# A change to a kernel

A Trainium2 kernel in Tile for eight cores. Each change is traced through the code before it is run; then its result is given, and at the end why.

## The reference

~~~python
import math
import jax, jax.numpy as jnp
from jax import lax
import numpy as np
D_MODEL = 1024
BATCH = 1
SEQ = 256
DEPTH = 1
DEC_BATCH = 1
DEC_SEQ = 2048
PAST_LEN = 128
EPS = 1e-6
POOL_WINDOWS = (2, 4, 8, 16)
POOL_GROUPS = len(POOL_WINDOWS)
POOL_WIDTH = D_MODEL
POOL_GDIM = POOL_WIDTH // POOL_GROUPS
FOUR_GROUPS = 4
FOUR_WIDTH = D_MODEL // 2
FOUR_GDIM = FOUR_WIDTH // FOUR_GROUPS
ATTN_HEADS = 4
ATTN_WIDTH = D_MODEL // 2
HEAD_DIM = ATTN_WIDTH // ATTN_HEADS
N_MEM = 256
N_BRANCH = 3
IN_SPLITS = (POOL_WIDTH, POOL_WIDTH, FOUR_WIDTH, FOUR_WIDTH, ATTN_WIDTH, ATTN_WIDTH, N_BRANCH * D_MODEL)
IN_WIDTH = sum(IN_SPLITS)
kernel_name = "gated_pool_fourier_memxattn_encoder"
def rmsnorm(x, g):
    xf = x.astype(jnp.float32)
    r = lax.rsqrt(jnp.mean(xf * xf, axis=-1, keepdims=True) + EPS)
    return (xf * r * g.astype(jnp.float32)).astype(x.dtype)
def split_cols(z):
    offs = np.cumsum(IN_SPLITS)[:-1]
    return jnp.split(z, offs, axis=-1)
def pool_mixer(u, w_grp, scale):
    B, S, _ = u.shape
    ug = u.reshape(B, S, POOL_GROUPS, POOL_GDIM).astype(jnp.float32)
    cs = jnp.concatenate([jnp.zeros((B, 1, POOL_GROUPS, POOL_GDIM), jnp.float32), jnp.cumsum(ug, axis=1)], axis=1)
    t = np.arange(S)
    outs = []
    for g, w in enumerate(POOL_WINDOWS):
        half = w // 2
        lo = np.clip(t - half, 0, S)
        hi = np.clip(t + half, 0, S)
        cnt = jnp.asarray((hi - lo).astype(np.float32))[None, :, None]
        csg = cs[:, :, g]
        win_sum = jnp.take(csg, jnp.asarray(hi), axis=1) - jnp.take(csg, jnp.asarray(lo), axis=1)
        outs.append(win_sum / cnt - ug[:, :, g])
    p = jnp.stack(outs, axis=2).astype(u.dtype)
    y = jnp.einsum('bsgc,gcd->bsgd', p, w_grp).reshape(B, S, POOL_WIDTH)
    return y * scale
def fourier_mixer(u, w_grp):
    B, S, _ = u.shape
    uh = u.reshape(B, S, FOUR_GROUPS, FOUR_GDIM).astype(jnp.float32)
    f = jnp.fft.fftn(uh, axes=(1, 3), norm='ortho').real.astype(u.dtype)
    return jnp.einsum('bsgc,gcd->bsgd', f, w_grp).reshape(B, S, FOUR_WIDTH)
def memory_xattn(q, mem_n, w_kv):
    B, S, _ = q.shape
    kv = mem_n @ w_kv
    k, v = jnp.split(kv, 2, axis=-1)
    qh = q.reshape(B, S, ATTN_HEADS, HEAD_DIM)
    kh = k.reshape(B, N_MEM, ATTN_HEADS, HEAD_DIM)
    vh = v.reshape(B, N_MEM, ATTN_HEADS, HEAD_DIM)
    s = jnp.einsum('bshd,bmhd->bhsm', qh, kh).astype(jnp.float32) * (1.0 / math.sqrt(HEAD_DIM))
    p = jax.nn.softmax(s, axis=-1).astype(vh.dtype)
    o = jnp.einsum('bhsm,bmhd->bshd', p, vh)
    return o.reshape(B, S, ATTN_WIDTH)
def trunk(x, mem, norm_in, norm_mem, w_in, w_pool_grp, pool_scale, w_four_grp, w_kv,
          w_pool_out, w_four_out, w_attn_out, b_gate, w_o, norm_f):
    for l in range(DEPTH):
        xn = rmsnorm(x, norm_in[l])
        mn = rmsnorm(mem, norm_mem[l])
        pv, pg, fv, fg, q, ag, mg = split_cols(xn @ w_in[l])
        ya = (pool_mixer(pv, w_pool_grp[l], pool_scale[l]) * jax.nn.silu(pg)) @ w_pool_out[l]
        yb = (fourier_mixer(fv, w_four_grp[l]) * jax.nn.silu(fg)) @ w_four_out[l]
        yc = (memory_xattn(q, mn, w_kv[l]) * jax.nn.silu(ag)) @ w_attn_out[l]
        ga, gb, gc = jnp.split(jax.nn.sigmoid(mg + b_gate[l]), N_BRANCH, axis=-1)
        merged = ga * ya + gb * yb + gc * yc
        x = x + merged @ w_o[l]
    return rmsnorm(x, norm_f)
def setup_float32(seed: int = 0) -> dict:
    key = jax.random.key(0)
    ks = jax.random.split(key, 20)
    f32 = jnp.float32
    nrm = lambda k, shp, s: jax.random.normal(k, shp, f32) * s
    return {
        'x_prompt': nrm(ks[0], (BATCH, SEQ, D_MODEL), 1.0),
        'x_sample': nrm(ks[1], (DEC_BATCH, DEC_SEQ, D_MODEL), 1.0),
        'mem_prompt': nrm(ks[2], (BATCH, N_MEM, D_MODEL), 1.0),
        'mem_sample': nrm(ks[3], (DEC_BATCH, N_MEM, D_MODEL), 1.0),
        'norm_in': 1.0 + nrm(ks[4], (DEPTH, D_MODEL), 0.05),
        'norm_mem': 1.0 + nrm(ks[5], (DEPTH, D_MODEL), 0.05),
        'w_in': nrm(ks[6], (DEPTH, D_MODEL, IN_WIDTH), D_MODEL ** -0.5),
        'w_pool_grp': nrm(ks[7], (DEPTH, POOL_GROUPS, POOL_GDIM, POOL_GDIM), POOL_GDIM ** -0.5),
        'pool_scale': 1.0 + nrm(ks[8], (DEPTH, POOL_WIDTH), 0.05),
        'w_four_grp': nrm(ks[9], (DEPTH, FOUR_GROUPS, FOUR_GDIM, FOUR_GDIM), FOUR_GDIM ** -0.5),
        'w_kv': nrm(ks[10], (DEPTH, D_MODEL, 2 * ATTN_WIDTH), D_MODEL ** -0.5),
        'w_pool_out': nrm(ks[11], (DEPTH, POOL_WIDTH, D_MODEL), POOL_WIDTH ** -0.5),
        'w_four_out': nrm(ks[12], (DEPTH, FOUR_WIDTH, D_MODEL), FOUR_WIDTH ** -0.5),
        'w_attn_out': nrm(ks[13], (DEPTH, ATTN_WIDTH, D_MODEL), ATTN_WIDTH ** -0.5),
        'b_gate': nrm(ks[14], (DEPTH, N_BRANCH * D_MODEL), 0.1),
        'w_o': nrm(ks[15], (DEPTH, D_MODEL, D_MODEL), D_MODEL ** -0.5),
        'norm_f': 1.0 + nrm(ks[16], (D_MODEL,), 0.05),
    }
def reference_float32(x_prompt, x_sample, mem_prompt, mem_sample, norm_in, norm_mem, w_in, w_pool_grp,
              pool_scale, w_four_grp, w_kv, w_pool_out, w_four_out, w_attn_out, b_gate, w_o, norm_f):
    y_prompt = trunk(x_prompt, mem_prompt, norm_in, norm_mem, w_in, w_pool_grp, pool_scale, w_four_grp,
                     w_kv, w_pool_out, w_four_out, w_attn_out, b_gate, w_o, norm_f)
    y_sample = trunk(x_sample, mem_sample, norm_in, norm_mem, w_in, w_pool_grp, pool_scale, w_four_grp,
                     w_kv, w_pool_out, w_four_out, w_attn_out, b_gate, w_o, norm_f)
    return (y_prompt, y_sample)
_drawn_inputs = setup_float32
def setup_float32(seed=0):
    import zlib
    import numpy as np
    out = dict(_drawn_inputs(seed))
    spreads = {}
    factors = {'norm_mem': 8.0, 'pool_scale': 4.466, 'b_gate': 4.364}
    for name, (base, spread) in spreads.items():
        noise = np.random.default_rng([zlib.crc32(name.encode()), seed]).standard_normal(out[name].shape)
        drawn = base * np.exp(spread * noise) if base else spread * noise
        out[name] = __import__('jax').numpy.asarray(drawn.astype(out[name].dtype))
    for name, factor in factors.items():
        out[name] = (out[name] * factor).astype(out[name].dtype)
    return out
def setup_inputs():
    return {k: jnp.asarray(v).astype(jnp.bfloat16) for k, v in setup_float32(0).items()}
def reference(**inputs):
    out = reference_float32(**{k: v.astype(jnp.float32) for k, v in inputs.items()})
    return jax.tree.map(lambda v: v.astype(jnp.bfloat16), out)
~~~

## The kernel

This version passes the check below. Parts that the changes do not touch are left out, as marked.

~~~python
from contextlib import ExitStack
import numpy as np
import ml_dtypes
import concourse.bass as bass
from concourse import mybir
from concourse.expressions import smax, smin
from concourse.libnrt import PhysicalAddress, logical_to_physical_core_id
from concourse.replica_groups import get_dma_mask_from_physical
BF = mybir.dt.bfloat16
F32 = mybir.dt.float32
ALU = mybir.AluOpType
ACT = mybir.ActivationFunctionType
AX = mybir.AxisListType
GROUPS = [list(range(8))]
NP_BF = ml_dtypes.bfloat16
EPS = 1e-6
WIN = (2, 4, 8, 16)
CA, CP, CB = 0, 128, 160
NT = 288
def input_shard_spec():
    s = ("core_a", "core_b", "hbm")
    return {"mem_prompt": (None, s, None), "mem_sample": (None, s, None)}
def _bases(r):
    return 64 * r, 960 - 64 * r, 1024 + 64 * r, 1984 - 64 * r
def _selection_tables():
    out = np.zeros((8, 116, 116), np.float32)
    for r in range(8):
        for s, b in enumerate(_bases(r)):
            for h, (first, load) in enumerate(((b - 8, max(b - 8, 0)), (b + 64, min(b + 64, 2040)))):
                for c in range(8):
                    if 0 <= first + c < 2048:
                        out[r, 16 * s + 8 * h + first + c - load, 16 * s + 8 * h + c] = 1
        base = min(max(32 * r - 8, 0), 208)
        for c in range(48):
            t = 32 * r - 8 + c
            if 0 <= t < 256:
                out[r, 64 + t - base, 64 + c] = 1
        if r:
            for row, signs in ((112, (1, 1, 1, 1)), (56, (1, 1, -1, -1)), (24, (1, -1, -1, 1)), (113, (1, -1, 1, -1))):
                out[r, row, 112:116] = signs
        else:
            for row, signs in ((112, (1, 1, 0, 0)), (113, (1, -1, 0, 0)), (114, (0, 0, 1, 1)), (115, (0, 0, 1, -1))):
                out[r, row, 112:116] = signs
    return out.astype(NP_BF)
def _pair_table():
    p = np.arange(128)
    return np.concatenate([(p[:, None] % n == p[None, :] % n).astype(np.float32) for n in (64, 32)], axis=1)
def _dft_tables():
    S = 2048
    sc = 0.5 / np.sqrt(S * 128.0)
    n = (64 * np.arange(8)[:, None, None] + 16 * np.arange(4)[None, None, :] + np.arange(16)[None, :, None]).reshape(128, 4)
    out = np.zeros((8, 128, 4, 260), np.float32)
    alt = np.zeros((8, 1, 66), np.float32)
    for r in range(8):
        f = np.array([64 * r, 960 - 64 * r])
        ev = (f[:, None] + 2 * np.arange(33)).reshape(-1)
        od = (f[:, None] + 2 * np.arange(32) + 1).reshape(-1)
        o = 0
        for fn in (np.cos, np.sin):
            for k in (ev, od):
                out[r, :, :, o:o + len(k)] = fn(2 * np.pi * ((n[..., None] * k) % S) / S) * sc
                o += len(k)
        out[r, 0, 0, 196:260] = np.where(od % 4 == 1, sc, -sc)
        alt[r, 0] = np.where(ev % 4 == 0, sc, -sc)
    SP = 256
# ... lines 66 to 68 left out
    for r in range(8):
        s = 32 * r + np.arange(32)
        for i in range(2):
            tok = (32 * R + 16 * i + q).reshape(-1)
            ang = 2 * np.pi * ((tok[:, None] * s[None, :]) % SP) / SP
            tp[r, :, i, :32] = np.cos(ang) * scp
            tp[r, :, i, 32:] = np.sin(ang) * scp
    return out.astype(NP_BF), alt.astype(NP_BF), tp.astype(NP_BF)
def _channel_table():
    k = np.arange(128)
    ang = 2 * np.pi * ((k[:, None] * k[None, :]) % 128) / 128
    return np.concatenate([np.cos(ang), np.sin(ang)], axis=1).astype(NP_BF)
def _edge_table():
    out = np.zeros((8, 4, 32), np.float32)
    for r in range(8):
        t = np.concatenate([64 * r + np.arange(8), 2040 - 64 * r + np.arange(8), 32 * r + np.arange(8), 32 * r + 24 + np.arange(8)])
        S = np.repeat([2048, 256], 16)
        for g, w in enumerate(WIN):
            out[r, g] = w / (np.minimum(t + w // 2, S) - np.maximum(t - w // 2, 0))
    return out
def kernel(tc, ins, outs):
    nc = tc.nc
    PEe, DV, AC, PO, SY = nc.tensor, nc.vector, nc.scalar, nc.gpsimd, nc.sync
    ORDERED = {mybir.EngineType.PE, mybir.EngineType.Activation, mybir.EngineType.DVE}
# ... lines 93 to 101 left out
    xs_in, xp_in = ins["x_sample"], ins["x_prompt"]
    w_in = ins["w_in"]
    with ExitStack() as es:
# ... lines 105 to 111 left out
        def ps(dt=F32):
            return psp.tile([128, 512 if dt == F32 else 1024], dt, tag="ps", name="ps")
        def wslot():
            return wr.tile([128, 8, 512], BF, tag="w", name="w")
        def wtile(src, nk=8, after=None):
            t = wslot()
            v = t[:] if nk == 8 else t[:].rearrange("p k n -> p (k n)").rearrange("p (k n) -> p k n", k=nk)
            return behind(SY.dma_start(out=v, in_=src.rearrange("(k p) n -> p k n", p=128)), after, v)
        def behind(d, after, v=None):
            if after is not None:
                tc.add_manual_dep(d.ins, after.ins.name, mybir.DependencyInfo(mybir.DependencyClass.Sync, mybir.DependencyReason.DATA),
                                  reason="load behind the exchange")
            return v
        def win(c, after=None):
            return wtile(w_in[0, :, c * 512:(c + 1) * 512], after=after)
        xA = ear.tile([128, 1024], BF, name="xA")
        xB = ear.tile([128, 1024], BF, name="xB")
        xH = ear.tile([116, 1024], BF, name="xH")
        xP = ear.tile([128, 256], BF, name="xP")
        mem = ear.tile([64, 1024], BF, name="mem")
        sel = ear.tile([116, 116], BF, name="sel")
        ident = cst.tile([128, 128], BF, name="ident")
        vrow = ear.tile([48, 128], BF, name="vrow")
        epst = cst.tile([128, 1], F32, name="epst")
        warm = ear.tile([128, 512], BF, name="warm")
        sq0 = cst.tile([128, 1], F32, name="sq0")
        DV.memset(epst[:], EPS)
        DV.memset(warm[:], 0.0)
        eps4 = cst.tile([128, 1], F32, name="eps4")
        DV.memset(eps4[:], 4 * EPS)
        mhalf = cst.tile([128, 1], F32, name="mhalf")
        DV.memset(mhalf[:], -0.5)
        w_pg0 = wslot()
        v_pg0 = w_in[0, :, 1024:1536].rearrange("(k p) n -> p k n", p=128)
        pid = SY.partition_id()
        AC.dma_start(out=w_pg0[:, 0:2, :], in_=v_pg0[:, 0:2, :])
        AC.activation(sq0[:], epst[:], ACT.Sqrt)
        seg = (pid * 64, 960 - pid * 64, 1024 + pid * 64, 1984 - pid * 64)
        for i, b in enumerate(seg):
            SY.dma_start(out=(xA, xB)[i // 2][64 * (i % 2):64 * (i % 2) + 64, :], in_=xs_in[0, bass.ds(b, 64), :])
        for h in range(4):
            SY.dma_start(out=xP[h * 32:h * 32 + 32, :], in_=xp_in[0, bass.ds(pid * 32, 32), h * 256:(h + 1) * 256])
        PO.dma_start(out=vrow[0:8, :], in_=ins["norm_in"][0, :].rearrange("(k p) -> k p", p=128))
        PO.dma_start(out=ident[:], in_=identt[:, :])
        id4 = ident[:].rearrange("p (h q) -> p h q", h=4)
        pr2 = ear.tile([128, 2, 32], F32, name="pr2")
        pr1 = ear.tile([128, 32], F32, name="pr1")
        pr4 = ear.tile([128, 4, 32], F32, name="pr4")
        PO.tensor_tensor(pr2[:], id4[:, 0:2, :], id4[:, 2:4, :], op=ALU.add)
        PO.tensor_tensor(pr1[:], pr2[:, 0, :], pr2[:, 1, :], op=ALU.add)
        PO.tensor_copy(pr4[:], pr1[:].unsqueeze(1).to_broadcast([128, 4, 32]))
        for k in (2, 5):
            SY.dma_start(out=w_pg0[:, k:k + 3, :], in_=v_pg0[:, k:k + 3, :])
        w_pg = [w_pg0, win(3)]
        SY.dma_start(out=xH[64:112, :], in_=xp_in[0, bass.ds(smin(smax(pid * 32 - 8, 0), 208), 48), :])
        for i, b in enumerate(seg):
            SY.dma_start(out=xH[16 * i:16 * i + 8, :], in_=xs_in[0, bass.ds(smax(b - 8, 0) if i == 0 else b - 8, 8), :])
            SY.dma_start(out=xH[16 * i + 8:16 * i + 16, :], in_=xs_in[0, bass.ds(smin(b + 64, 2040) if i == 3 else b + 64, 8), :])
        for i, b in ((112, seg[0]), (113, seg[2])):
            SY.dma_start(out=xH[i:i + 1, :], in_=xs_in[0, bass.ds(b, 1), :])
        for i in (0, 1):
            PO.dma_start(out=xH[114 + i:115 + i, :], in_=xs_in[0, 512 + 1024 * i:513 + 1024 * i, :])
        for nm, a, b in (("norm_mem", 8, 16), ("pool_scale", 16, 24), ("b_gate", 24, 48)):
            PO.dma_start(out=vrow[a:b, :], in_=ins[nm][0, :].rearrange("(k p) -> k p", p=128))
        w_q = win(6)
        SY.dma_start(out=sel[:], in_=selt[bass.ds(pid, 1), :, :].rearrange("o p c -> (o p) c"))
        SY.dma_start(out=mem[0:32, :], in_=ins["mem_prompt"][0, :, :])
        SY.dma_start(out=mem[32:64, :], in_=ins["mem_sample"][0, :, :])
        w_ag = win(7)
        w_k = wtile(ins["w_kv"][0, :, 0:512])
        w_v = wtile(ins["w_kv"][0, :, 512:1024])
        w_fv = win(4)
        edge = ear.tile([128, 4, 32], F32, name="edge")
        SY.dma_start(out=edge[:], in_=edget[bass.ds(pid, 1), :, :].rearrange("o g t -> (o g t)").partition_broadcast(128))
        w_pv = [win(0), win(1)]
        w_fg = win(5)
        w_mg = [win(8)]
        wg = ear.tile([128, 4, 2, 256], BF, name="wg")
        SY.dma_start(out=wg[:], in_=ins["w_pool_grp"][0].rearrange("g (i p) d -> p g i d", p=128))
        wfg = ear.tile([128, 4, 128], BF, name="wfg")
        SY.dma_start(out=wfg[:], in_=ins["w_four_grp"][0].rearrange("g p d -> p g d"))
        chan = ear.tile([128, 256], BF, name="chan")
        DT = ear.tile([128, 4, 260], BF, name="DT")
        AT = ear.tile([1, 66], BF, name="AT")
        TP = ear.tile([128, 2, 64], BF, name="TP")
# ... lines 197 to 203 left out
        def square_sums(src, T, nm, n=512):
            qa, r = (ear.tile([T, 1], F32, name=f"q{i}{nm}") for i in range(2))
            ja = tmp.tile([128, 1024], BF, tag="ja", name="ja", bufs=3)
            if n:
                AC.activation(ja[0:T, 0:n], src[:, 0:n], ACT.Square, scale=1.0 / 32, accum_out=qa[:])
            if n == 1024:
                return qa, None, r
            qb = ear.tile([T, 1], F32, name=f"q2{nm}")
            DV.scalar_tensor_tensor(ja[0:T, n:1024], src[:, n:1024], 1.0 / 1024, src[:, n:1024], op0=ALU.mult, op1=ALU.mult,
# ... lines 213 to 217 left out
        def root(q, T):
            AC.activation(q[2][:], q[0][:], ACT.Sqrt, bias=(epst[0:T, :] if q[1] is None else q[1][:]))
        def pool_root(q, T, nm):
            r = ear.tile([T, 1], F32, name="rp" + nm)
            PO.tensor_scalar(q[0][:], q[0][:], EPS, None, op0=ALU.add)
            PO.tensor_tensor(r[:], q[0][:], mhalf[0:T, :], op=ALU.pow)
            return r
        def scale_rows(src, q):
            DV.reciprocal(q[2][:], q[2][:])
            DV.tensor_scalar(src[:], src[:], q[2][:], None, op0=ALU.mult)
        vec = cst.tile([128, 8], F32, name="vec")
        xt = act.tile([128, 8, NT], BF, name="xt")
        xh = ear.tile([128, 8, 116], BF, name="xh")
        xs = ear.tile([128, 8, 368], BF, name="xs")
        def transposes(src, d, n):
            ts = []
            for h in range(2):
                t = ps()
                for kk in range(4):
                    k = 4 * h + kk
                    PEe.matmul(t[:, kk * n:(kk + 1) * n], lhsT=src[:, k * 128:(k + 1) * 128], rhs=d, start=True, stop=True)
                ts.append(t[:, 0:4 * n].rearrange("p (k c) -> p k c", k=4))
            return ts
# ... lines 241 to 246 left out
        qP = ear.tile([128, 1], F32, name="qP")
        jP = tmp.tile([128, 1024], BF, tag="ja", name="ja", bufs=3)
# ... lines 249 to 251 left out
        first = [ps(), ps(), ps(), ps()]
        R0, RN = CP, NT - CP
        def transpose_rows(src, n, out):
            for k in range(8):
                PEe.matmul(out(k), lhsT=src[:, k * 128:(k + 1) * 128], rhs=ident[:, 0:n], start=True, stop=True)
        def evac(eng, k, m, dst, t, n):
            if eng is AC:
                for i in range(m):
                    AC.activation(dst[:, k + i, :], t[:, i * n:(i + 1) * n], ACT.Copy, scale=vec[:, k + i:k + i + 1])
            else:
                DV.tensor_tensor(dst[:, k:k + m, :], t[:, 0:m * n].rearrange("p (k c) -> p k c", k=m),
                                 vec[:, k:k + m].unsqueeze(2).to_broadcast([128, m, n]), op=ALU.mult)
        def first_tiles(ks, c0, n):
            for k in ks:
                for m, t in enumerate(first):
                    PEe.matmul(t[:, c0:c0 + n], lhsT=w_pg[0][:, k, m * 128:(m + 1) * 128], rhs=xt[:, k, c0:c0 + n], start=k == 0, stop=k == 7)
        transpose_rows(xA, 128, lambda k: tA[k // 4][:, (k % 4) * 128:(k % 4 + 1) * 128])
        sP = ps()
        PEe.matmul(sP[:, 0:1], lhsT=pr4[:].rearrange("p h q -> p (h q)"), rhs=qP[:], start=True, stop=True)
        xtA, xtR = xt[:, :, 0:128], xt[:, :, R0:NT]
        evac(AC, 0, 2, xtA, tA[0], 128)
        root(qB, 128)
        evac(AC, 2, 2, xtA, tA[0][:, 256:512], 128)
        rP = ear.tile([128, 1], F32, name="rP")
        AC.activation(rP[:], sP[:, 0:1], ACT.Sqrt, bias=epst[:])
        evac(DV, 4, 2, xtA, tA[1], 128)
        scale_rows(xB, qB)
        evac(DV, 6, 2, xtA, tA[1][:, 256:512], 128)
        DV.reciprocal(rP[:], rP[:])
        DV.tensor_scalar(xP[:], xP[:], rP[:], None, op0=ALU.mult)
        first_tiles(range(4), 0, 128)
        transpose_rows(xB, 128, lambda k: tR[k // 3][:, (k % 3) * RN + 32:(k % 3 + 1) * RN])
        first_tiles(range(4, 6), 0, 128)
        for k in range(8):
# ... lines 286 to 292 left out
        AC.activation(sq0[:], epst[:], ACT.Tanh)
        def norm_late(src, T, nm):
            r = pool_root(square_sums(src, T, nm, n=1024), T, nm)
            DV.tensor_scalar(src[:], src[:], r[:], None, op0=ALU.mult)
        def halos():
            for h, t in enumerate(transposes(xH, sel[:], 116)):
                DV.tensor_tensor(xh[:, 4 * h:4 * h + 4, :], t, vec[:, 4 * h:4 * h + 4].unsqueeze(2).to_broadcast([128, 4, 116]), op=ALU.mult)
        fp = ear.tile([128, 2, 8, 128], BF, name="fp")
        ft = ear.tile([128, 8, 368], BF, tag="sums", name="sums", bufs=2)
        ft = ft[:].rearrange("p k c -> p (k c)")[:, 0:2016].rearrange("p (i k c) -> p i k c", i=4, k=8)
        def fold_pairs(ops):
            a, b = xt[:, :, CA + 1:CA + 64], xt[:, :, CA + 127:CA + 64:-1]
            c, d = xt[:, :, CB + 1:CB + 64], xt[:, :, CB + 127:CB + 64:-1]
            for i, x, y, op in ((0, a, d, ALU.add), (1, c, b, ALU.add), (2, a, d, ALU.subtract), (3, c, b, ALU.subtract)):
                if i in ops:
                    DV.tensor_tensor(ft[:, i, :, :], x, y, op=op)
        def fold(i, op):
            for q in range(2):
                DV.tensor_tensor(fp[:, i, :, 64 * q + 1:64 * q + 64], ft[:, 2 * q, :, :], ft[:, 2 * q + 1, :, :], op=op)
            DV.tensor_copy(fp[:, i, :, :].rearrange("p k (q t) -> p k q t", q=2)[:, :, :, 0],
                           xh[:, :, 112:116].rearrange("p k (q a) -> p k q a", a=2)[:, :, :, i])
        xsv = xs[:, :, 0:320].rearrange("p k (s c) -> p k s c", s=4)
        def segments(i):
            c0 = (CA, CB)[i]
            DV.tensor_copy(xsv[:, :, 2 * i:2 * i + 2, 8:72], xt[:, :, c0:c0 + 128].rearrange("p k (s c) -> p k s c", s=2))
        def seg_halos():
            hv = xh[:, :, 0:64].rearrange("p k (s h c) -> p k s h c", s=4, h=2)
            for h, c in ((0, 0), (1, 72)):
                DV.tensor_copy(xsv[:, :, :, c:c + 8], hv[:, :, :, h, :])
            DV.tensor_copy(xs[:, :, 320:368], xh[:, :, 64:112])
        fills = [None, None, lambda: (segments(0), segments(1)), lambda: norm_late(xH, 116, "H"), None, lambda: fold_pairs((0, 1)),
                 lambda: (norm_late(mem, 64, "M"), fold_pairs((2, 3))), halos, seg_halos,
                 lambda: fold(0, ALU.add), lambda: fold(1, ALU.subtract)]
        def proj(w, m):
            t = ps()
            for k in range(8):
                PEe.matmul(t[:, 0:NT], lhsT=w[:, k, m * 128:(m + 1) * 128], rhs=xt[:, k, :], start=k == 0, stop=k == 7)
            return t
        def silu2(dst, t):
            th = tmp.tile([128, NT], F32, tag="th", name="th")
            AC.activation(th[:], t[:, 0:NT], ACT.Tanh, scale=0.5)
            DV.scalar_tensor_tensor(dst, th[:], 1.0, t[:, 0:NT], op0=ALU.add, op1=ALU.mult)
        spg = act.tile([128, 8, NT], BF, name="spg")
        for c in range(8):
            silu2(spg[:, c, :], first[c] if c < len(first) else proj(w_pg[c // 4], c % 4))
            if fills[c]:
                fills[c]()
        qT = act.tile([128, 4, NT], BF, name="qT")
        for h in range(4):
            AC.mul(qT[:, h, :], proj(w_q, h)[:, 0:NT], float(128 ** -0.5))
            if h < 3:
                fills[8 + h]()
        Us = ear.tile([128, 2, 512], BF, name="Us")
        Up = ear.tile([32, 512], BF, name="Up")
        pp = act.tile([128, 8, NT], BF, name="pp")
        vecm = cst.tile([128, 48], F32, name="vecm")
        mnT = ear.tile([128, 8, 64], BF, name="mnT")
        Ks = ear.tile([128, 256], BF, name="Ks")
        Vs = ear.tile([64, 512], BF, name="Vs")
        def fourier_u():
            for i in range(2):
                t = ps()
                for k in range(8):
                    PEe.matmul(t[:], lhsT=fp[:, i, k, :], rhs=w_fv[:, k, :], start=k == 0, stop=k == 7)
                last = AC.copy(Us[:, i, :], t[:])
            return last
        def fourier_up():
            t = ps()
            for k in range(8):
                for h in range(4):
                    PEe.matmul(t[h * 32:(h + 1) * 32, 0:128], lhsT=xt[:, k, CP:CP + 32], rhs=w_fv[:, k, h * 128:(h + 1) * 128],
                               start=k == 0, stop=k == 7, tile_position=(0, h * 32))
            for h in range(4):
                AC.copy(Up[:, h * 128:(h + 1) * 128], t[h * 32:(h + 1) * 32, 0:128])
        sums, dw = {-1: xs}, {}
        G = act.tile([128, 8, 3, NT], BF, name="G")
        gv = G[:].rearrange("p j b t -> p (j b t)")
        def window(g):
            a, st = sums[g - 1], max(1, 2 ** g)
            L = 368 - 2 ** (g + 1) + 1
            b = ear.tile([128, 8, 368], BF, tag="sums", name="sums", bufs=2)
            DV.tensor_tensor(b[:, :, 0:L], a[:, :, 0:L], a[:, :, st:st + L], op=ALU.add)
            sums[g] = b
        def scaled(g):
            dw[g] = (gv[:, g * 8 * NT:(g + 1) * 8 * NT].rearrange("p (k t) -> p k t", k=8) if g < 3
                     else ear.tile([128, 8, NT], BF, name="dw3")[:])
            AC.mul(dw[g], xt[:], float(WIN[g]))
        def deviation(g):
            hw, a = WIN[g] // 2, sums[g]
            for e, s0 in enumerate((8, 304, 328, 352)):
                DV.tensor_tensor(a[:, :, s0 - hw:s0 - hw + 8], a[:, :, s0 - hw:s0 - hw + 8],
                                 edge[:, g, 8 * e:8 * e + 8].unsqueeze(1).to_broadcast([128, 8, 8]), op=ALU.mult)
            for c0, s0 in ((CA, 8), (CB, 168)):
                d = dw[g][:, :, c0:c0 + 128].rearrange("p k (s c) -> p k s c", s=2)
                DV.tensor_tensor(d, a[:, :, s0 - hw:s0 - hw + 160].rearrange("p k (s c) -> p k s c", s=2)[:, :, :, 0:64], d, op=ALU.subtract)
            d = dw[g][:, :, CP:CP + 32]
            DV.tensor_tensor(d, a[:, :, 328 - hw:360 - hw], d, op=ALU.subtract)
        def pool(g):
            for i in range(2):
                c = 2 * g + i
                t = ps()
                for k in range(8):
                    PEe.matmul(t[:, 0:NT], lhsT=w_pv[c // 4][:, k, (c % 4) * 128:(c % 4 + 1) * 128], rhs=dw[g][:, k, :], start=k == 0, stop=k == 7)
                AC.mul(pp[:, c, :], t[:, 0:NT], 1.0 / WIN[g])
        def mem_rows():
            vps2 = ps()
            PEe.matmul(vps2[:, 0:48], lhsT=vrow[:], rhs=ident[0:48, 0:48], start=True, stop=True)
            DV.tensor_copy(vecm[:, 8:16], vps2[:, 8:16])
            DV.tensor_scalar(vecm[:, 16:48], vps2[:, 16:48], 0.5, None, op0=ALU.mult)
            t = ps()
            for k in range(8):
                PEe.matmul(t[:, k * 64:(k + 1) * 64], lhsT=mem[:, k * 128:(k + 1) * 128], rhs=ident[0:64, 0:64], start=True, stop=True)
            DV.tensor_tensor(mnT[:], t[:].rearrange("p (k m) -> p k m", k=8),
                             vecm[:, 8:16].unsqueeze(2).to_broadcast([128, 8, 64]), op=ALU.mult)
        def kv():
# ... lines 408 to 417 left out
            for h in range(2):
                last = AC.mul(Vs[:, h * 256:(h + 1) * 256], t[h * 64:(h + 1) * 64, 0:256], 0.5)
            return last
        sag = act.tile([128, 4, NT], BF, name="sag")
        side = [lambda: (mem_rows(), window(0), scaled(0)), lambda: (window(1), scaled(1)), lambda: (deviation(0), scaled(2)), lambda: window(2)]
        for h in range(4):
            silu2(sag[:, h, :], proj(w_ag, h))
            side[h]()
        startup.__exit__(None, None, None)
        Uall = ear.tile([128, 8, 1024], BF, name="Uall")
        Upall = ear.tile([128, 2, 512], BF, name="Upall")
        Kall = ear.tile([128, 8, 256], BF, name="Kall")
        Vall = ear.tile([128, 4, 512], BF, name="Vall")
        with tc.collective(replica_groups=GROUPS, shared_outs=[Uall[:], Upall[:], Kall[:], Vall[:]], sems=4) as cc:
# ... lines 432 to 435 left out
            i3 = cc.remote_dma_broadcast_einops(Vall[:], Vs[:], remote_sem=cc.sems[3], repeat="R (i p) c -> S (R p) i c", sizes={"i": 4})
            fourier_up()
            i1 = cc.remote_dma_broadcast_einops(Upall[:], Up[:], remote_sem=cc.sems[1], repeat="R (i p) c -> S (R p) i c", sizes={"i": 2})
            scaled(3)
            deviation(1)
            window(3)
            deviation(2)
            deviation(3)
            us = fourier_u()
            late.__exit__(None, None, None)
            i0 = cc.remote_dma_broadcast_einops(Uall[:], Us[:].rearrange("p i c -> p (i c)"), remote_sem=cc.sems[0], repeat="R (j p) c -> S (R p) j c", sizes={"j": 8})
            w_mg.append(win(9, after=us))
            behind(SY.dma_start(out=DT[:], in_=dftt[bass.ds(pid, 1)].rearrange("o p i s -> (o p) i s")), us)
            behind(SY.dma_start(out=AT[:], in_=altt[bass.ds(pid, 1)].rearrange("o p s -> (o p) s")), us)
            behind(SY.dma_start(out=TP[:], in_=dftpt[bass.ds(pid, 1)].rearrange("o p i s -> (o p) i s")), us)
            behind(SY.dma_start(out=chan[:], in_=chant[:, :]), us)
            w_mg += [win(10 + i, after=us) for i in range(4)]
            for g in range(4):
# ... lines 454 to 458 left out
        sfg = act.tile([128, 4, NT], BF, name="sfg")
        za, zb, zc = spg, sfg, sag
        CW = act.tile([128, 3, 4, 128], BF, name="CW")
        def job_za(c):
            g, d2 = c // 2, c % 2
            t = ps()
            for i in range(2):
                PEe.matmul(t[:, 0:NT], lhsT=wg[:, g, i, d2 * 128:(d2 + 1) * 128], rhs=pp[:, 2 * g + i, :], start=i == 0, stop=i == 1)
            DV.scalar_tensor_tensor(za[:, c, :], t[:, 0:NT], vecm[:, 16 + c:17 + c], spg[:, c, :], op0=ALU.mult, op1=ALU.mult)
        Kv = Kall[:].rearrange("p r (h m) -> p r h m", h=4)
        blocks = ((CA, 128, 2), (CB, 128, 2), (CP, 32, 0))
        PN, PT = {}, {}
        def softmax(t, nh):
            nm = tmp.tile([128, 2], F32, tag="nm", name="nm")
            DV.tensor_reduce(nm[:, 0:nh], t[:, 0:nh * 256].rearrange("p (h m) -> p h m", h=nh), axis=AX.X, op=ALU.max, negate=True)
            pe = tmp.tile([128, 2, 256], BF, tag="pe", name="pe")
            rs = tmp.tile([128, 2], F32, tag="rs", name="rs")
            for hh in range(nh):
                AC.activation(pe[:, hh, :], t[:, hh * 256:(hh + 1) * 256], ACT.Exp, bias=nm[:, hh:hh + 1], accum_out=rs[:, hh:hh + 1])
            DV.reciprocal(rs[:, 0:nh], rs[:, 0:nh])
            for hh in range(nh):
                DV.tensor_scalar(pe[:, hh, :], pe[:, hh, :], rs[:, hh:hh + 1], None, op0=ALU.mult)
            return pe
# ... lines 482 to 494 left out
        def job_t(n):
            nh = 2 if n < 4 else 1
            tt = ps(BF)
            for a in range(2 * nh):
                PEe.transpose(tt[:, a * 128:(a + 1) * 128], PN[n][:, a // 2, (a % 2) * 128:(a % 2 + 1) * 128], ident[:])
            pt = act.tile([128, 2 * nh, 128], BF, name=f"pt{n}")
            AC.copy(pt[:], tt[:, 0:256 * nh].rearrange("p (a t) -> p a t", a=2 * nh))
            PT[n] = pt
        def job_pv(h):
            t = ps()
            for bi, (c0, T, i0) in enumerate(blocks):
                for i in range(2):
                    PEe.matmul(t[:, c0:c0 + T], lhsT=Vall[:, i0 + i, h * 128:(h + 1) * 128], rhs=PT[2 * bi + h // 2][:, (h % 2) * 2 + i, :] if T == 128 else PT[4][:, i, h * 32:(h + 1) * 32],
                               start=i == 0, stop=i == 1)
            DV.tensor_tensor(zc[:, h, :], t[:, 0:NT], sag[:, h, :], op=ALU.mult)
        def job_cw():
            for i in range(2):
                t = ps()
                for g in range(4):
                    PEe.matmul(t[:, g * 128:(g + 1) * 128], lhsT=chan[:, i * 128:(i + 1) * 128], rhs=wfg[:, g, :], start=True, stop=True)
                tv = t[:].rearrange("p (g d) -> p g d", g=4)
                AC.copy(CW[:, i, :, :], tv)
                if i == 1:
                    AC.mul(CW[:, 2, :, :], tv, -1.0)
        Uv = Uall[:].rearrange("p (q i) (a c) -> p q i a c", q=2, a=2)
        PQ = {}
        PARTS = ((0, 0, 0, 66), (0, 1, 66, 64), (1, 0, 130, 66), (1, 1, 196, 64))
        def job_d(g):
# ... lines 523 to 531 left out
            pq = tmp.tile([128, 324], BF, tag="pq", name="pq", bufs=2)
# ... lines 533 to 538 left out
        def job_ch(g):
# ... lines 540 to 544 left out
            q = tmp.tile([128, 130], F32, tag="dq", name="dq", bufs=2)
            v = tmp.tile([128, 2, 128], F32, tag="dv", name="dv", bufs=2)
            AC.copy(q[:], y[:, 130:260])
            yv, qv = (x.rearrange("p (f k) -> p f k", f=2) for x in (y[:, 0:130], q[:]))
            DV.tensor_tensor(v[:, 0, :].rearrange("p (f k) -> p f k", f=2), yv[:, :, 0:64], qv[:, :, 0:64], op=ALU.subtract)
            for f in range(2):
                DV.tensor_tensor(v[:, 1, 64 * f:64 * f + 64], yv[:, 1 - f, 64:0:-1], qv[:, 1 - f, 64:0:-1], op=ALU.add)
            for i, c0 in ((0, CA), (1, CB)):
                DV.tensor_tensor(zb[:, g, c0:c0 + 128], v[:, i, :], sfg[:, g, c0:c0 + 128], op=ALU.mult)
            DV.tensor_tensor(zb[:, g, CP:CP + 32], y[:, 260:292], sfg[:, g, CP:CP + 32], op=ALU.mult)
        def main_g(i):
            br, j = i // 8, i % 8
            t = proj(w_mg[br * 2 + j // 4], j % 4)
            AC.activation(G[:, j, br, :], t[:, 0:NT], ACT.Tanh, scale=0.5, bias=vecm[:, 24 + i:25 + i])
        mains = [lambda h=h: silu2(sfg[:, h, :], proj(w_fg, h)) for h in range(4)]
        mains += [lambda i=i: main_g(i) for i in range(24)]
        Z, S_, T_, V_, D_, C_ = ([(f, i) for i in range(n)] for f, n in
                                 ((job_za, 8), (job_s, 5), (job_t, 5), (job_pv, 4), (job_d, 4), (job_ch, 4)))
        CWJ = [(lambda _: job_cw(), 0)]
        jobs = [[Z[0]], [Z[1]], [Z[2], Z[3]], [S_[0]], [Z[4], S_[1]], [S_[2]], [Z[5], T_[0]], [S_[3]], [T_[1]], [S_[4]], [T_[2]], [T_[3]], CWJ,
                [T_[4]], [V_[0]], [D_[0]], [D_[1]], [C_[0], V_[1]], [D_[2]], [C_[1], V_[2]], [D_[3]], [C_[2], V_[3]], [], [C_[3]],
                [Z[6]], [Z[7]], [], []]
        assert len(jobs) == len(mains)
        for n, m in enumerate(mains):
            m()
            for f, i in jobs[n] if n < len(jobs) else ():
                f(i)
        tc.keep_in_program_order(AC.activation(sq0[:], epst[:], ACT.Sqrt))
# ... lines 573 to 575 left out
        w_fo = wtile(ins["w_four_out"][0], nk=4)
        w_ao = wtile(ins["w_attn_out"][0], nk=4)
        w_o = [wtile(ins["w_o"][0, :, h * 512:(h + 1) * 512]) for h in range(2)]
        units = {"A0": (CA, 64, 2, 0), "A1": (CA + 64, 64, 2, 960), "P": (CP, 32, 4, 0), "B0": (CB, 64, 2, 1024),
                 "B1": (CB + 64, 32, 4, 1984), "B2": (CB + 96, 32, 4, 2016)}
        DOWN = ("A1", "B1", "B2")
        rows = {nm: pid * 32 if nm == "P" else u[3] + pid * (-64 if nm in DOWN else 64) for nm, u in units.items()}
        xr, land = {}, {}
        nf = lat.tile([128, 512], BF, name="nf")
        nfp = lat.tile([128, 256], BF, name="nfp")
        id2 = lat.tile([128, 128], BF, name="id2")
        DV.tensor_scalar(id2[:], ident[:], 2.0, None, op0=ALU.mult)
        pair = lat.tile([128, 256], F32, name="pair")
        SY.dma_start(out=pair[:], in_=pairt[:, :])
        for h in range(2):
            SY.dma_start(out=nf[h * 64:(h + 1) * 64, :], in_=ins["norm_f"][h * 512:(h + 1) * 512].partition_broadcast(64))
        for h in range(4):
            SY.dma_start(out=nfp[h * 32:(h + 1) * 32, :], in_=ins["norm_f"][h * 256:(h + 1) * 256].partition_broadcast(32))
        for nm, (c0, T, nh, u0) in units.items():
            W = 1024 // nh
            src = (xp_in if nm == "P" else xs_in)[0, bass.ds(rows[nm], T), :]
            xr[nm] = lat.tile([128, W], BF, name="xr" + nm)
            for h in range(nh):
                SY.dma_start(out=xr[nm][h * T:(h + 1) * T, :], in_=src[:, h * W:(h + 1) * W])
        mT = lat.tile([128, 8, NT], BF, name="mT")
        for i, nms in enumerate((("A0", "A1"), ("B0", "P", "B1"), ("B2",))):
            lt, p0 = lat.tile([128, 8, 1024], BF, name=f"land{i}"), 0
            for nm in nms:
                land[nm] = lt[p0:p0 + units[nm][1], :, :]
                p0 += units[nm][1]
        out_p, out_s = outs[0], outs[1]
        is0 = pid == 0
        def outproj(c0, T, js, add=DV):
            jn = 2 if T == 64 else 1
            for j in js:
                t = ps()
# ... lines 612 to 622 left out
                t3 = tmp.tile([128, 480], BF, tag="t3", name="t3")
# ... lines 624 to 626 left out
                s = tmp.tile([128, 160], BF, tag="s3", name="s3")
# ... lines 628 to 630 left out
        LATE = ("B0", "B1", "B2")
        OWN = ("B1", "B2")
        def final_mm(nms):
            ts = {nm: ps() for nm in nms}
            for nm in nms:
                if nm not in LATE:
                    continue
                W = 1024 // units[nm][2]
# ... lines 639 to 642 left out
            for ks, ns in steps:
                for nm in ns:
                    c0, T, nh, _ = units[nm]
                    W = 1024 // nh
# ... lines 647 to 651 left out
            for nm in nms:
                W = 1024 // units[nm][2]
                jk = tmp.tile([128, 1024], BF, tag="ja", name="ja", bufs=3)
                qq = lat.tile([128, 1], F32, name="qq" + nm)
                y = ts[nm]
                y = lat.tile([128, 512], F32, tag="y", name="y", bufs=3)
# ... lines 658 to 664 left out
        Y = {}
        def final_norm(nm):
# ... lines 667 to 670 left out
            r = lat.tile([128, 1], F32, name="rf" + nm)
            AC.activation(r[:], t2[:, 0:1], ACT.Sqrt, bias=eps4[:], scale=4.0)
            DV.reciprocal(r[:], r[:])
            o = lat.tile([128, 1024 // nh], BF, name="o" + nm)
# ... lines 675 to 679 left out
        def slot(nm, r):
            return 7 - r if nm in DOWN else r
        def deliver(cc, sent, landed):
            for arm in tc.SwitchCoreId([mybir.EngineType.Pool], n=128):
# ... lines 684 to 686 left out
                if rank:
                    mask = get_dma_mask_from_physical(arm.pa.phys, root.phys)
                    for sem, nm, o in sent:
                        c0, T, nh, u0 = units[nm]
                        W = 1024 // nh
# ... lines 692 to 702 left out
            for sem, nm, o in landed:
# ... lines 704 to 708 left out
                W = 1024 // nh
# ... lines 710 to 718 left out
            def out_(nm):
                return sem[nm], nm, final_norm(nm)
# ... lines 721 to 748 left out
~~~

## The check

Each version is built for the chip and then run in the instruction-level simulator with its race detector on. The run must end, and the outputs must be finite and agree with the reference within bounds. A version can fail by a data race, a semaphore race, a deadlock, NaN or inf, wrong values, a read of memory that it has not written, or a refusal by the build. The simulator fills memory that was never written with NaN and refuses most reads of bytes that still belong to an earlier tile. Tile gives a tile its slot at its first write; tiles of one tag take their slots in the order in which the code first writes them, while other ready work may be reordered; a deadlock over slots is found when the kernel is built.

## Change 1, to the kernel above

~~~diff
--- before.py
+++ after.py
@@ -21,7 +21,8 @@
     s = ("core_a", "core_b", "hbm")
     return {"mem_prompt": (None, s, None), "mem_sample": (None, s, None)}
 def _bases(r):
-    return 64 * r, 960 - 64 * r, 1024 + 64 * r, 1984 - 64 * r
+    return 64 * r, 1024 + 64 * r, 960 - 64 * r, 1984 - 64 * r
+HALO = {(0, 0): 0, (1, 0): 9, (2, 1): 18, (3, 1): 26, (0, 1): 34, (1, 1): 42, (2, 0): 50, (3, 0): 58}
 def _selection_tables():
     out = np.zeros((8, 116, 116), np.float32)
     for r in range(8):
@@ -29,18 +30,19 @@
             for h, (first, load) in enumerate(((b - 8, max(b - 8, 0)), (b + 64, min(b + 64, 2040)))):
                 for c in range(8):
                     if 0 <= first + c < 2048:
-                        out[r, 16 * s + 8 * h + first + c - load, 16 * s + 8 * h + c] = 1
+                        out[r, HALO[s, h] + first + c - load, 16 * s + 8 * h + c] = 1
         base = min(max(32 * r - 8, 0), 208)
         for c in range(48):
             t = 32 * r - 8 + c
             if 0 <= t < 256:
-                out[r, 64 + t - base, 64 + c] = 1
+                out[r, 66 + t - base, 64 + c] = 1
+        n0, n1 = (8 if r else 0), 17
         if r:
-            for row, signs in ((112, (1, 1, 1, 1)), (56, (1, 1, -1, -1)), (24, (1, -1, -1, 1)), (113, (1, -1, 1, -1))):
-                out[r, row, 112:116] = signs
+            terms = ((n0, (1, 1, 1, 1)), (HALO[3, 1], (1, 1, -1, -1)), (HALO[2, 1], (1, -1, -1, 1)), (n1, (1, -1, 1, -1)))
         else:
-            for row, signs in ((112, (1, 1, 0, 0)), (113, (1, -1, 0, 0)), (114, (0, 0, 1, 1)), (115, (0, 0, 1, -1))):
-                out[r, row, 112:116] = signs
+            terms = ((n0, (1, 1, 0, 0)), (n1, (1, -1, 0, 0)), (114, (0, 0, 1, 1)), (115, (0, 0, 1, -1)))
+        for row, signs in terms:
+            out[r, row, 112:116] = signs
     return out.astype(NP_BF)
 def _pair_table():
     p = np.arange(128)
@@ -146,9 +148,9 @@
         pid = SY.partition_id()
         AC.dma_start(out=w_pg0[:, 0:2, :], in_=v_pg0[:, 0:2, :])
         AC.activation(sq0[:], epst[:], ACT.Sqrt)
-        seg = (pid * 64, 960 - pid * 64, 1024 + pid * 64, 1984 - pid * 64)
-        for i, b in enumerate(seg):
-            SY.dma_start(out=(xA, xB)[i // 2][64 * (i % 2):64 * (i % 2) + 64, :], in_=xs_in[0, bass.ds(b, 64), :])
+        xv = xs_in[0].rearrange("(s n) c -> s n c", s=2)
+        SY.dma_start(out=xA[:], in_=xv[:, bass.ds(pid * 64, 64), :])
+        SY.dma_start(out=xB[:], in_=xv[:, bass.ds(960 - pid * 64, 64), :])
         for h in range(4):
             SY.dma_start(out=xP[h * 32:h * 32 + 32, :], in_=xp_in[0, bass.ds(pid * 32, 32), h * 256:(h + 1) * 256])
         PO.dma_start(out=vrow[0:8, :], in_=ins["norm_in"][0, :].rearrange("(k p) -> k p", p=128))
@@ -163,17 +165,15 @@
         for k in (2, 5):
             SY.dma_start(out=w_pg0[:, k:k + 3, :], in_=v_pg0[:, k:k + 3, :])
         w_pg = [w_pg0, win(3)]
-        SY.dma_start(out=xH[64:112, :], in_=xp_in[0, bass.ds(smin(smax(pid * 32 - 8, 0), 208), 48), :])
-        for i, b in enumerate(seg):
-            SY.dma_start(out=xH[16 * i:16 * i + 8, :], in_=xs_in[0, bass.ds(smax(b - 8, 0) if i == 0 else b - 8, 8), :])
-            SY.dma_start(out=xH[16 * i + 8:16 * i + 16, :], in_=xs_in[0, bass.ds(smin(b + 64, 2040) if i == 3 else b + 64, 8), :])
-        for i, b in ((112, seg[0]), (113, seg[2])):
-            SY.dma_start(out=xH[i:i + 1, :], in_=xs_in[0, bass.ds(b, 1), :])
-        for i in (0, 1):
-            PO.dma_start(out=xH[114 + i:115 + i, :], in_=xs_in[0, 512 + 1024 * i:513 + 1024 * i, :])
+        for a, n, b in ((0, 9, smax(pid * 64 - 8, 0)), (9, 9, 1016 + pid * 64), (18, 8, 1024 - pid * 64), (26, 8, smin(2048 - pid * 64, 2040))):
+            SY.dma_start(out=xH[a:a + n, :], in_=xs_in[0, bass.ds(b, n), :])
+        PO.dma_start(out=xH[114:116, :], in_=xv[:, 512:513, :])
         for nm, a, b in (("norm_mem", 8, 16), ("pool_scale", 16, 24), ("b_gate", 24, 48)):
             PO.dma_start(out=vrow[a:b, :], in_=ins[nm][0, :].rearrange("(k p) -> k p", p=128))
         w_q = win(6)
+        for a, b in ((34, pid * 64 + 64), (50, 952 - pid * 64)):
+            SY.dma_start(out=xH[a:a + 16, :], in_=xv[:, bass.ds(b, 8), :])
+        SY.dma_start(out=xH[66:114, :], in_=xp_in[0, bass.ds(smin(smax(pid * 32 - 8, 0), 208), 48), :])
         SY.dma_start(out=sel[:], in_=selt[bass.ds(pid, 1), :, :].rearrange("o p c -> (o p) c"))
         SY.dma_start(out=mem[0:32, :], in_=ins["mem_prompt"][0, :, :])
         SY.dma_start(out=mem[32:64, :], in_=ins["mem_sample"][0, :, :])
@@ -300,16 +300,16 @@
         fp = ear.tile([128, 2, 8, 128], BF, name="fp")
         ft = ear.tile([128, 8, 368], BF, tag="sums", name="sums", bufs=2)
         ft = ft[:].rearrange("p k c -> p (k c)")[:, 0:2016].rearrange("p (i k c) -> p i k c", i=4, k=8)
-        def fold_pairs(ops):
-            a, b = xt[:, :, CA + 1:CA + 64], xt[:, :, CA + 127:CA + 64:-1]
-            c, d = xt[:, :, CB + 1:CB + 64], xt[:, :, CB + 127:CB + 64:-1]
-            for i, x, y, op in ((0, a, d, ALU.add), (1, c, b, ALU.add), (2, a, d, ALU.subtract), (3, c, b, ALU.subtract)):
-                if i in ops:
-                    DV.tensor_tensor(ft[:, i, :, :], x, y, op=op)
+        def halves(t):
+            return t.rearrange("p k (s c) -> p k s c", s=2)
+        def fold_pairs(i, op):
+            a, b = halves(xt[:, :, CA:CA + 128]), halves(xt[:, :, CB:CB + 128])
+            for s in range(2):
+                DV.tensor_tensor(ft[:, 2 * i + s, :, :], a[:, :, s, 1:64], b[:, :, 1 - s, 63:0:-1], op=op)
         def fold(i, op):
-            for q in range(2):
-                DV.tensor_tensor(fp[:, i, :, 64 * q + 1:64 * q + 64], ft[:, 2 * q, :, :], ft[:, 2 * q + 1, :, :], op=op)
-            DV.tensor_copy(fp[:, i, :, :].rearrange("p k (q t) -> p k q t", q=2)[:, :, :, 0],
+            fv = ft.rearrange("p (q s) k c -> p s k q c", q=2)
+            DV.tensor_tensor(halves(fp[:, i, :, :])[:, :, :, 1:64], fv[:, 0], fv[:, 1], op=op)
+            DV.tensor_copy(halves(fp[:, i, :, :])[:, :, :, 0],
                            xh[:, :, 112:116].rearrange("p k (q a) -> p k q a", a=2)[:, :, :, i])
         xsv = xs[:, :, 0:320].rearrange("p k (s c) -> p k s c", s=4)
         def segments(i):
@@ -320,9 +320,8 @@
             for h, c in ((0, 0), (1, 72)):
                 DV.tensor_copy(xsv[:, :, :, c:c + 8], hv[:, :, :, h, :])
             DV.tensor_copy(xs[:, :, 320:368], xh[:, :, 64:112])
-        fills = [None, None, lambda: (segments(0), segments(1)), lambda: norm_late(xH, 116, "H"), None, lambda: fold_pairs((0, 1)),
-                 lambda: (norm_late(mem, 64, "M"), fold_pairs((2, 3))), halos, seg_halos,
-                 lambda: fold(0, ALU.add), lambda: fold(1, ALU.subtract)]
+        fills = [None, None, lambda: (segments(0), segments(1)), lambda: norm_late(xH, 116, "H"), None, lambda: fold_pairs(0, ALU.add),
+                 lambda: (norm_late(mem, 64, "M"), fold_pairs(1, ALU.subtract)), halos]
         def proj(w, m):
             t = ps()
             for k in range(8):
@@ -332,16 +331,6 @@
             th = tmp.tile([128, NT], F32, tag="th", name="th")
             AC.activation(th[:], t[:, 0:NT], ACT.Tanh, scale=0.5)
             DV.scalar_tensor_tensor(dst, th[:], 1.0, t[:, 0:NT], op0=ALU.add, op1=ALU.mult)
-        spg = act.tile([128, 8, NT], BF, name="spg")
-        for c in range(8):
-            silu2(spg[:, c, :], first[c] if c < len(first) else proj(w_pg[c // 4], c % 4))
-            if fills[c]:
-                fills[c]()
-        qT = act.tile([128, 4, NT], BF, name="qT")
-        for h in range(4):
-            AC.mul(qT[:, h, :], proj(w_q, h)[:, 0:NT], float(128 ** -0.5))
-            if h < 3:
-                fills[8 + h]()
         Us = ear.tile([128, 2, 512], BF, name="Us")
         Up = ear.tile([32, 512], BF, name="Up")
         pp = act.tile([128, 8, NT], BF, name="pp")
@@ -418,8 +407,19 @@
             for h in range(2):
                 last = AC.mul(Vs[:, h * 256:(h + 1) * 256], t[h * 64:(h + 1) * 64, 0:256], 0.5)
             return last
+        spg = act.tile([128, 8, NT], BF, name="spg")
+        for c in range(8):
+            silu2(spg[:, c, :], first[c] if c < len(first) else proj(w_pg[c // 4], c % 4))
+            if fills[c]:
+                fills[c]()
+        qT = act.tile([128, 4, NT], BF, name="qT")
+        qside = [lambda: (seg_halos(), fold(0, ALU.add), fold(1, ALU.subtract), scaled(0)), lambda: window(0), lambda: window(1),
+                 lambda: (deviation(0), scaled(1))]
+        for h in range(4):
+            AC.mul(qT[:, h, :], proj(w_q, h)[:, 0:NT], float(128 ** -0.5))
+            qside[h]()
         sag = act.tile([128, 4, NT], BF, name="sag")
-        side = [lambda: (mem_rows(), window(0), scaled(0)), lambda: (window(1), scaled(1)), lambda: (deviation(0), scaled(2)), lambda: window(2)]
+        side = [mem_rows, lambda: (window(2), scaled(2)), lambda: deviation(1), lambda: (window(3), scaled(3))]
         for h in range(4):
             silu2(sag[:, h, :], proj(w_ag, h))
             side[h]()
@@ -436,9 +436,6 @@
             i3 = cc.remote_dma_broadcast_einops(Vall[:], Vs[:], remote_sem=cc.sems[3], repeat="R (i p) c -> S (R p) i c", sizes={"i": 4})
             fourier_up()
             i1 = cc.remote_dma_broadcast_einops(Upall[:], Up[:], remote_sem=cc.sems[1], repeat="R (i p) c -> S (R p) i c", sizes={"i": 2})
-            scaled(3)
-            deviation(1)
-            window(3)
             deviation(2)
             deviation(3)
             us = fourier_u()
@@ -546,9 +543,10 @@
             v = tmp.tile([128, 2, 128], F32, tag="dv", name="dv", bufs=2)
             AC.copy(q[:], y[:, 130:260])
             yv, qv = (x.rearrange("p (f k) -> p f k", f=2) for x in (y[:, 0:130], q[:]))
-            DV.tensor_tensor(v[:, 0, :].rearrange("p (f k) -> p f k", f=2), yv[:, :, 0:64], qv[:, :, 0:64], op=ALU.subtract)
+            vv = v[:].rearrange("p f (h c) -> p f h c", h=2)
+            DV.tensor_tensor(vv[:, :, 0, :], yv[:, :, 0:64], qv[:, :, 0:64], op=ALU.subtract)
             for f in range(2):
-                DV.tensor_tensor(v[:, 1, 64 * f:64 * f + 64], yv[:, 1 - f, 64:0:-1], qv[:, 1 - f, 64:0:-1], op=ALU.add)
+                DV.tensor_tensor(vv[:, f, 1, :], yv[:, 1 - f, 64:0:-1], qv[:, 1 - f, 64:0:-1], op=ALU.add)
             for i, c0 in ((0, CA), (1, CB)):
                 DV.tensor_tensor(zb[:, g, c0:c0 + 128], v[:, i, :], sfg[:, g, c0:c0 + 128], op=ALU.mult)
             DV.tensor_tensor(zb[:, g, CP:CP + 32], y[:, 260:292], sfg[:, g, CP:CP + 32], op=ALU.mult)
@@ -576,9 +574,9 @@
         w_fo = wtile(ins["w_four_out"][0], nk=4)
         w_ao = wtile(ins["w_attn_out"][0], nk=4)
         w_o = [wtile(ins["w_o"][0, :, h * 512:(h + 1) * 512]) for h in range(2)]
-        units = {"A0": (CA, 64, 2, 0), "A1": (CA + 64, 64, 2, 960), "P": (CP, 32, 4, 0), "B0": (CB, 64, 2, 1024),
+        units = {"A0": (CA, 64, 2, 0), "A1": (CA + 64, 64, 2, 1024), "P": (CP, 32, 4, 0), "B0": (CB, 64, 2, 960),
                  "B1": (CB + 64, 32, 4, 1984), "B2": (CB + 96, 32, 4, 2016)}
-        DOWN = ("A1", "B1", "B2")
+        DOWN = ("B0", "B1", "B2")
         rows = {nm: pid * 32 if nm == "P" else u[3] + pid * (-64 if nm in DOWN else 64) for nm, u in units.items()}
         xr, land = {}, {}
         nf = lat.tile([128, 512], BF, name="nf")
~~~

### Trace

1. The diff in order:
   - `_bases`, `HALO`, `_selection_tables`: segment order becomes 64r, 1024+64r, 960-64r, 1984-64r, and xH gets a new row map.
   - Loads: xA and xB by one DMA each through `xv`; xH by fewer DMAs, some after `w_q`.
   - `fold_pairs`, `fold`, `halves`, `fills`: ft, fp and xt indices.
   - The spg and qT loops move below `kv`; `qside` and `side` reorder window, scaled and deviation (tag "sums", bufs=2; dw; G).
   - The collective block loses `scaled(3)`, `deviation(1)`, `window(3)`.
   - `job_ch`: the v layout. `units` and `DOWN`: A1 and B0 swap.

2. Are all xH rows written, each with what sel expects? The four loads fill 0..8 from max(64r-8,0), 9..17 from 1016+64r, 18..25 from 1024-64r, and 26..33 from min(2048-64r,2040). The `xv` loads fill 34..49 (64r+64, then 1024+64r+64) and 50..65 (952-64r, then 1976-64r). The prompt fills 66..113, and 114..115 hold tokens 512 and 1536. That totals 116 rows with no gap or overlap.
   HALO at r=3 (segments 192, 1216, 768, 1792):
   - (0,0) loads 184 at row 0, (1,0) loads 1208 at row 9.
   - (2,1) wants 832 = 1024-192, at row 18; (3,1) wants 1856 = 2048-192, at row 26.
   - (0,1) 256 at 34, (1,1) 1280 at 42, (2,0) 760 at 50, (3,0) 1784 at 58.
   
   All match. At r=0, (0,0) and (3,1) get no entry because the tokens fall outside 0..2047. Their rows are still loaded in bounds (0..8 and 2040..2047), so no unwritten row meets a zero coefficient. At r=7 the largest `xv` index is 512+8=520, below 1024.

3. Do the centre terms in columns 112..115 keep their tokens? For r≥1, row 8 is 64r, row HALO[3,1]=26 is 2048-64r, row 18 is 1024-64r, and row 17 is 1016+64r+8=1024+64r. The old rows 112, 56, 24 and 113 held those same tokens in that order, with the same signs. For r=0, row 0 is token 0 and row 17 is 1024; 114 and 115 are unchanged. The terms agree.

4. Are the new DMA operands legal? `xA[:]` is [128,1024] and its source is [2,64,1024]: equal counts, unequal ranks. The existing edge load pairs `edge[:]` [128,4,32] with a [128,128] broadcast, so a rank difference is accepted there, although that one merges within a partition. Here the SBUF side keeps partitions in dim 0 and the split is on the DRAM side. The Trainium skill's DMA page warns against an SBUF pattern stepping partitions in a later dim and recommends blocking on the DRAM side, which is this form. That page's rule for the engine count gives 2 engines from sizes 2 and 128, a matter of speed. Row order is s=0 (64r) in partitions 0..63 and s=1 (1024+64r) in 64..127, matching `_bases`. The 16-row xH loads have the same form. Whether the builder insists on equal shapes stays the residual doubt.

5. Does `fold_pairs` keep the pairings? CA holds 64r and 1024+64r; CB holds 960-64r and 1984-64r. For s=0, `a[:, :, 0, 1:64]` is 64r+t, and `b[:, :, 1, 63:0:-1]` is 1984-64r+64-t = 2048-64r-t. For s=1 the pair is 1024+64r+t and 1024-64r-t. With i=0 and add these are old ft 0 and 1; with i=1 and subtract, old 2 and 3. Each has 63 columns.
   In `fold`, `fv[:, 0]` is ft[2q] and `fv[:, 1]` is ft[2q+1], shaped [128,8,2,63], the same as the output. That is a partition dim and three free dims, starting at partition 0. The written values equal the old q loop.

6. Do segment copies, halos and edges follow the order? `segments` puts CA into s=0,1 and CB into s=2,3; sel columns use 16*s with the same s. `edge` covers 64r at column 8 and 2040-64r at 304. Segment 0 is still 64r and segment 3, columns 248..311, is still 1984-64r. Consistent.

7. Does the sums rotation deadlock or read overwritten data? First writes run ft, window0, window1, window2, window3 over two slots.
   - ft's last readers are the folds, in `qside[0]`; window(1), in `qside[2]`, takes its slot.
   - window(1) reads sums[0] before deviation(0) multiplies it in place; deviation(0) in `qside[3]` precedes window(2).
   - window(2) reads sums[1] before deviation(1); window(3) follows deviation(1) and reads sums[2] before deviation(2).
   
   Every release precedes the next claim in code order. xs is complete before window(0): `seg_halos` is in `qside[0]`, `segments` in fill 2. scaled(0..3) each precede their deviation: (0) qside 0, (1) qside 3, (2) side 1, (3) side 3. No cycle appears.

8. Are names and PSUM order intact after the move? spg and qT now follow G, sums, window and `kv`; only tile() calls and definitions stand between, with no write. `fills` has exactly 8 entries for c=0..7. PSUM tiles are requested in the old sequence, since the moved DV and AC work needs none. dw3 gets its slot earlier in ear under the same name and is used later by `pool(3)`; Uall, also in ear, is created after `startup` closes, so ear outlives it. Moving xH loads behind `win(6)` leaves them before fill 3's `norm_late`, and the removed collective lines carried no explicit wait. Whether `win(6)` waits on xH's readers: w_pg0's users are `first_tiles`, issued before any fill. No loop.

9. Does `job_ch` land in the new token order? `vv[:, :, 0, :]` puts block 64r into v[0] half 0 and block 960-64r into v[1] half 0. For f=0, `yv[:, 1, 64:0:-1]` mirrors 960-64r+j to 1088-(j-64r), which is 1024+64r upward, into v[0] half 1. For f=1 it gives 1984-64r into v[1] half 1. CA then is 64r, 1024+64r and CB 960-64r, 1984-64r. The frequency tables keep their own `f`, so they are unaffected. Operands are fp32, one from PSUM and one from SBUF: legal.

10. Do the units agree? A1 at CA+64 is 1024+64r, ascending; B0 at CB is 960-64r, in `DOWN`. `rows` and `slot` both read `DOWN`, so residual rows and landing slots follow. T and nh of both are unchanged, so land shapes and B0's LATE membership hold. How the output rows are formed is in left-out lines of `deliver`; not judged.

11. Weighing: no printed line yields a fault. The riskiest new accesses are the [2,64,1024] loads, closed by equal counts with the partition in dim 0 on the SBUF side, and the token permutation, closed by steps 2, 5, 9 and 10. The forecast is that the version should pass, with doubt left for the unseen delivery lines and the builder's shape check.

Verdict before the run: it passes the check (chance of passing: 82 in 100).

### Result

The version passed the check.

## Why change 1 passed

A near version gave wrong values:

~~~text
AssertionError: relative error 9.262367e-01 > 2e-2
assert 0.9262366761100922 < 0.02
~~~

From that version to this one (the hunks that bear on the fault; 6 others are left out):

~~~diff
--- before.py
+++ after.py
@@ -22,5 +22,6 @@
     return {"mem_prompt": (None, s, None), "mem_sample": (None, s, None)}
 def _bases(r):
-    return 64 * r, 960 - 64 * r, 1024 + 64 * r, 1984 - 64 * r
+    return 64 * r, 1024 + 64 * r, 960 - 64 * r, 1984 - 64 * r
+HALO = {(0, 0): 0, (1, 0): 9, (2, 1): 18, (3, 1): 26, (0, 1): 34, (1, 1): 42, (2, 0): 50, (3, 0): 58}
 def _selection_tables():
     out = np.zeros((8, 116, 116), np.float32)
@@ -147,5 +149,4 @@
         AC.dma_start(out=w_pg0[:, 0:2, :], in_=v_pg0[:, 0:2, :])
         AC.activation(sq0[:], epst[:], ACT.Sqrt)
-        seg = (pid * 64, 960 - pid * 64, 1024 + pid * 64, 1984 - pid * 64)
         xv = xs_in[0].rearrange("(s n) c -> s n c", s=2)
         SY.dma_start(out=xA[:], in_=xv[:, bass.ds(pid * 64, 64), :])
@@ -302,14 +301,14 @@
         ft = ear.tile([128, 8, 368], BF, tag="sums", name="sums", bufs=2)
         ft = ft[:].rearrange("p k c -> p (k c)")[:, 0:2016].rearrange("p (i k c) -> p i k c", i=4, k=8)
-        def fold_pairs(ops):
-            a, b = xt[:, :, CA + 1:CA + 64], xt[:, :, CA + 127:CA + 64:-1]
-            c, d = xt[:, :, CB + 1:CB + 64], xt[:, :, CB + 127:CB + 64:-1]
-            for i, x, y, op in ((0, a, d, ALU.add), (1, c, b, ALU.add), (2, a, d, ALU.subtract), (3, c, b, ALU.subtract)):
-                if i in ops:
-                    DV.tensor_tensor(ft[:, i, :, :], x, y, op=op)
+        def halves(t):
+            return t.rearrange("p k (s c) -> p k s c", s=2)
+        def fold_pairs(i, op):
+            a, b = halves(xt[:, :, CA:CA + 128]), halves(xt[:, :, CB:CB + 128])
+            for s in range(2):
+                DV.tensor_tensor(ft[:, 2 * i + s, :, :], a[:, :, s, 1:64], b[:, :, 1 - s, 63:0:-1], op=op)
         def fold(i, op):
-            for q in range(2):
-                DV.tensor_tensor(fp[:, i, :, 64 * q + 1:64 * q + 64], ft[:, 2 * q, :, :], ft[:, 2 * q + 1, :, :], op=op)
-            DV.tensor_copy(fp[:, i, :, :].rearrange("p k (q t) -> p k q t", q=2)[:, :, :, 0],
+            fv = ft.rearrange("p (q s) k c -> p s k q c", q=2)
+            DV.tensor_tensor(halves(fp[:, i, :, :])[:, :, :, 1:64], fv[:, 0], fv[:, 1], op=op)
+            DV.tensor_copy(halves(fp[:, i, :, :])[:, :, :, 0],
                            xh[:, :, 112:116].rearrange("p k (q a) -> p k q a", a=2)[:, :, :, i])
         xsv = xs[:, :, 0:320].rearrange("p k (s c) -> p k s c", s=4)
@@ -548,7 +544,8 @@
             AC.copy(q[:], y[:, 130:260])
             yv, qv = (x.rearrange("p (f k) -> p f k", f=2) for x in (y[:, 0:130], q[:]))
-            DV.tensor_tensor(v[:, 0, :].rearrange("p (f k) -> p f k", f=2), yv[:, :, 0:64], qv[:, :, 0:64], op=ALU.subtract)
+            vv = v[:].rearrange("p f (h c) -> p f h c", h=2)
+            DV.tensor_tensor(vv[:, :, 0, :], yv[:, :, 0:64], qv[:, :, 0:64], op=ALU.subtract)
             for f in range(2):
-                DV.tensor_tensor(v[:, 1, 64 * f:64 * f + 64], yv[:, 1 - f, 64:0:-1], qv[:, 1 - f, 64:0:-1], op=ALU.add)
+                DV.tensor_tensor(vv[:, f, 1, :], yv[:, 1 - f, 64:0:-1], qv[:, 1 - f, 64:0:-1], op=ALU.add)
             for i, c0 in ((0, CA), (1, CB)):
                 DV.tensor_tensor(zb[:, g, c0:c0 + 128], v[:, i, :], sfg[:, g, c0:c0 + 128], op=ALU.mult)
@@ -578,7 +575,7 @@
         w_ao = wtile(ins["w_attn_out"][0], nk=4)
         w_o = [wtile(ins["w_o"][0, :, h * 512:(h + 1) * 512]) for h in range(2)]
-        units = {"A0": (CA, 64, 2, 0), "A1": (CA + 64, 64, 2, 960), "P": (CP, 32, 4, 0), "B0": (CB, 64, 2, 1024),
+        units = {"A0": (CA, 64, 2, 0), "A1": (CA + 64, 64, 2, 1024), "P": (CP, 32, 4, 0), "B0": (CB, 64, 2, 960),
                  "B1": (CB + 64, 32, 4, 1984), "B2": (CB + 96, 32, 4, 2016)}
-        DOWN = ("A1", "B1", "B2")
+        DOWN = ("B0", "B1", "B2")
         rows = {nm: pid * 32 if nm == "P" else u[3] + pid * (-64 if nm in DOWN else 64) for nm, u in units.items()}
         xr, land = {}, {}
~~~

The easiest place to break is the token order: one permutation is spelled out separately in the loads, `_bases`, `HALO`, the folds, `job_ch`, `units` and `DOWN`. The new loads `xv[:, bass.ds(pid * 64, 64), :]` and `xv[:, bass.ds(960 - pid * 64, 64), :]` put 64r, 1024+64r in xA and 960-64r, 1984-64r in xB. `_bases` now returns that same order, `fold_pairs` takes `b[:, :, 1 - s, 63:0:-1]`, `vv` puts the mirrored halves second, and A1 starts at 1024 while B0 starts at 960 in `DOWN`.

The near version already has the `xv` load of xA (a context line in its diff; the xB load is the line after it, which the hunk does not change). It still has the old `_bases`, `fold_pairs`, `v` layout and `units`. CA's second half then holds 1024+64r and CB's first half 960-64r. The old `fold_pairs` still pairs `a` with `d` rightly, but `c` with `b` becomes 960-64r+t with 1088+64r-t: the intended pairs in reversed order and, under subtract, with the opposite sign. The old `v` layout puts 960-64r in CA's second half, and A1's residual is read from 960-64r. Finite but wrong output follows, matching "relative error 9.262367e-01 > 2e-2". Which consumer contributes most is not shown by the message. The rule comes from the code: every consumer must name the tokens that the load put in that column.

On a chip. No chip run of this version is shown, and a pass in the simulator leaves that open.

The trace in hindsight. The forecast was right. Steps 2, 5, 9 and 10 decided it: they carried the permutation from load to halo, fold, channel output and units. Step 4's count of 2 engines follows the page's rule with the patterns carried as written: 2 is the largest k that divides both 2 and 128. Recounting the 116 rows, the r=3 halo tokens and the 2048-64r-t pairing finds no error. Step 2's bound is wrong, though its conclusion holds: at r=7 the xB load through `xv` already ends at 512+64=576, and the descending loads reach furthest at r=0, the halo load to 952+8=960 and xB to 960+64=1024, which is exactly the end of that dimension. The pass settles step 4's doubt on unequal shapes and step 10's on `deliver`, which rested on left-out lines; step 8's freedom from a cycle around `win(6)` also rested partly on unprinted pool sizes.

To carry over. When a load's row order is permuted, follow each token base through every table, slice, mirrored view and output row map that names it, and require all of them to agree with the new order.
